# A change to a kernel

A Trainium2 kernel in raw Bass. Each change is traced through the code before it is run; then its result is given, and at the end why.

## The inputs

From the reference program:

~~~python
D_MODEL = 1024
BATCH = 1
SEQ = 256
DEPTH = 1
EPS = 1e-6
NEG_INF = -1e30
FORCE_BONUS = 1e4
NSA_HEADS = 8
NSA_KV_GROUPS = 2
NSA_HPG = NSA_HEADS // NSA_KV_GROUPS
NSA_HEAD_DIM = 64
CMP_BLOCK = 32
CMP_STRIDE = 16
CMP_HIDDEN = 128
SEL_BLOCK = 64
SEL_TOPK = 16
N_LOCAL_FORCED = 2
WINDOW = 512
SEL_Q_CHUNK = 64
Q_BLOCK = 128
MLA_HEADS = 8
MLA_Q_LORA = 256
MLA_KV_LORA = 128
MLA_NOPE_DIM = 64
MLA_ROPE_DIM = 32
MLA_V_DIM = 64
ROPE_THETA = 10000.0
PEER_HEADS = 8
PEER_N_KEYS = 128
PEER_N_EXPERTS = PEER_N_KEYS * PEER_N_KEYS
PEER_QUERY_DIM = 256
PEER_TOPK = 16
PEER_TOKEN_CHUNK = 256
NSA_Q_W = NSA_HEADS * NSA_HEAD_DIM
NSA_KV_W = NSA_KV_GROUPS * NSA_HEAD_DIM
NSA_GATE_W = 3 * NSA_HEADS
MLA_OUT_W = MLA_HEADS * MLA_V_DIM
IN_SPLITS = (NSA_Q_W, NSA_KV_W, NSA_KV_W, NSA_KV_W, NSA_KV_W, NSA_KV_W, NSA_KV_W, NSA_GATE_W,
             MLA_Q_LORA, MLA_KV_LORA, MLA_ROPE_DIM, D_MODEL, D_MODEL)
IN_WIDTH = sum(IN_SPLITS)
~~~

The reference program's inputs, by name, type and shape:

~~~text
x: float32 [1, 256, 1024]
positions: int32 [1, 256]
norm1_g: float32 [1, 1024]
w_in: float32 [1, 1024, 3768]
nsa_cmp_pos_k: float32 [1, 32, 64]
nsa_cmp_w1_k: float32 [1, 2048, 128]
nsa_cmp_w2_k: float32 [1, 128, 64]
nsa_cmp_pos_v: float32 [1, 32, 64]
nsa_cmp_w1_v: float32 [1, 2048, 128]
nsa_cmp_w2_v: float32 [1, 128, 64]
mla_q_norm_g: float32 [1, 256]
mla_kv_norm_g: float32 [1, 128]
mla_w_uq: float32 [1, 256, 768]
mla_w_ukv: float32 [1, 128, 1024]
w_branch_nsa: float32 [1, 512, 1024]
w_branch_mla: float32 [1, 512, 1024]
w_out: float32 [1, 1024, 1024]
norm2_g: float32 [1, 1024]
peer_w_query: float32 [1, 1024, 2048]
peer_sub_keys_1: float32 [1, 128, 128]
peer_sub_keys_2: float32 [1, 128, 128]
peer_expert_down: float32 [1, 16384, 1024]
peer_expert_up: float32 [1, 16384, 1024]
norm_f_g: float32 [1024]
~~~

## The kernel

This version passes the check below. Parts that the changes do not touch are left out, as marked.

~~~python
from contextlib import ExitStack
import numpy as np
import concourse.bass as bass
from concourse import mybir
F32 = mybir.dt.float32
U32 = mybir.dt.uint32
I32 = mybir.dt.int32
ALU = mybir.AluOpType
ACT = mybir.ActivationFunctionType
AXX = mybir.AxisListType.X
P = 128
DM = 1024
# ... lines 13 to 16 left out
NH = 8
# ... lines 18 to 20 left out
NK = 128
TOP = 16
EPS = 1e-6
NEG = -1e30
LOWEST = -3e38
GELU_C = 0.044715
GELU_S = float(np.sqrt(2.0 / np.pi))
RING = 8
SLOTS = TOP
STEPS = 2 * NH
LAST = STEPS - 1
DIAGS = SLOTS
LAG = 5
PICKS = 4
ADDED = (1, 3, 5, 7, 9, 11)
HALVED = (13, 14, 15)
WEIGHED = [k for k in range(SLOTS) if k not in ADDED + HALVED]
TAIL = STEPS * SLOTS - SLOTS - LAG
# ... lines 39 to 43 left out
class Steps:
    def __init__(self, eng, sem):
        self.eng, self.sem, self.n, self.turn = eng, sem, 0, 0
    def link(self, ins):
        ins.then_inc(self.sem, 1)
        self.n += 1
        self.eng.wait_ge(self.sem, self.turn + self.n)
    def mark(self, ins):
        ins.then_inc(self.sem, 1)
        self.n += 1
    def wait(self):
        self.eng.wait_ge(self.sem, self.turn + self.n)
def bc(ap, dims):
    return bass.AP(ap.tensor, ap.offset, [list(ap.ap[0])] + [list(d) for d in dims])
def up_place(n):
    if n < TAIL:
        return False, n % RING, n // RING + 1
    i = n - TAIL
    turn, i = i // (2 * RING), i % (2 * RING)
    if i % 2:
        return True, i // 2, STEPS * SLOTS // RING + 1 + turn
    slot = (TAIL + i // 2) % RING
    return False, slot, (TAIL + i // 2) // RING + 1 + turn
def block_program(nc, a, out):
    ctx = ExitStack()
    with ctx:
# ... lines 70 to 80 left out
        pool_bd = sb("pool_bd", 6400)
# ... lines 82 to 87 left out
        io16 = sb("io16", 16)
# ... lines 89 to 116 left out
        S_sb = [in_q(2, 256) for _ in range(2)]
        P_sb = [in_q(2, 256) for _ in range(2)]
        PT_sb = [in_q(512) for _ in range(2)]
        o_nsa = [in_q(512) for _ in range(2)]
# ... lines 121 to 137 left out
        w1 = [in_w(16, P) for _ in range(2)]
        kvc = [in_w(256) for _ in range(2)]
        kk = [[in_w(256) for _ in range(2)] for _ in range(2)]
        blk = [in_w(16, 32) for _ in range(2)]
        mla_tok = in_w(2, MLA_W)
        ropt = [in_w(12, 16) for _ in range(2)]
# ... lines 144 to 151 left out
        ring_up = view(region_w, 4096, RING, 1024)
        at[0] = 0
        def in_b(*dims):
            v = view(pool_bd, at[0], *dims)
            at[0] += int(np.prod(dims))
            return v
        qT = in_b(4, 256)
        keyT = [in_b(256) for _ in range(2)]
        val = [in_b(2, P) for _ in range(2)]
        qnT = in_b(4, 256)
        knT = in_b(4, 256)
        vml = in_b(2, 512)
        peT = in_b(3, 256)
        VBD = in_b(512)
# ... lines 166 to 168 left out
        maskC = sb("maskC", 32)
        blkmask = sb("blkmask", 8)
        PTc = sb("PTc", 256)
        coef = sb("coef", 64)
        sums = sb("sums", 56)
        mxs = sb("mxs", 8)
        assert at[0] <= 6400, at[0]
        at[0] = 0
        q_tok = in_b(256)
        q_T = in_b(256)
        top_v = in_b(2, TOP)
        top_if = in_b(2, TOP)
        scrap = in_b(256)
        cand = in_b(256)
        scrap2 = in_b(256)
        hot = in_b(512)
        ts_v = in_b(TOP)
# ... lines 186 to 192 stand in the diff
        d_stat = in_b(16)
        assert at[0] <= 5376
        top_i = sb("top_i", 32, U32)
        pos_i = sb("pos_i", 16, U32)
        ab_i = sb("ab_i", 32, U32)
        chosen = [sb(f"chosen{b}", TOP, U32) for b in range(PICKS)]
        pos_i32 = sb("pos_i32", 2, I32)
        x_in = [sem(f"x_in{t}") for t in range(2)]
        win_in = [sem(f"win_in{b}") for b in range(2)]
        win_q_in = sem("win_q_in")
        g1_in = sem("g1_in")
        vec_in, mla_w_in, cmp_w_in, g2_in, sk_sem, pos_in = (sem(n) for n in (
            "vec_in", "mla_w_in", "cmp_w_in", "g2_in", "sk_sem", "pos_in"))
        wbn_in, wbm_in, wo_in, wq_in, gf_in = (sem(n) for n in ("wbn_in", "wbm_in", "wo_in", "wq_in", "gf_in"))
        wq01_in = sem("wq01_in")
        kk_in = sem("kk_in")
        id_ready, mask_ready, const_ready = sem("id_ready"), sem("mask_ready"), sem("const_ready")
# ... lines 210 to 231 left out
        mg_mm, mg_cp, wo_mm, h_ready = sem("mg_mm"), sem("mg_cp"), sem("wo_mm"), sem("h_ready")
        ssq2, xt2_mm, xt2_cp, back_mm = sem("ssq2"), sem("xt2_mm"), sem("xt2_cp"), sem("back_mm")
        q_mm, q_cp, qt_mm, qt_cp, key_mm = (sem(n) for n in ("q_mm", "q_cp", "qt_mm", "qt_cp", "key_mm"))
        qd_cp = sem("qd_cp")
        keys_read, top_ready, exp_ready, soft_ready = (sem(n) for n in ("keys_read", "top_ready", "exp_ready", "soft_ready"))
        chosen_ready = sem("chosen_ready")
        dn_in = [sem(f"dn_in{r}") for r in range(RING)]
        up_in = [sem(f"up_in{r}") for r in range(RING)]
        dn_used, up_used = sem("dn_used"), sem("up_used")
        poly_ready, tanh_ready, cof_ready, diag_ready = (sem(n) for n in ("poly_ready", "tanh_ready", "cof_ready", "diag_ready"))
# ... lines 242 to 245 left out
        own_dve, own_act, own_pool = sem("own_dve"), sem("own_act"), sem("own_pool")
        UNITS = [(kind, t, j) for kind in ("sel", "win", "mla") for t in range(2) for j in range(4)]
# ... lines 248 to 269 left out
        def tile_of(s):
            return s // NH
        def expert_bank(s, half):
            return 2 * tile_of(s) + half
# ... lines 274 to 281 left out
        RSTD, GELU_C2, GELU_S1, HALF = 18, 36, 38, 40
        def per_token(what, t):
            return stat[:, what + t:what + t + 1]
        cols = [slice(half * 512, (half + 1) * 512) for half in range(2)]
        def up_row(n, at=slice(0, DM)):
            low, slot, _ = up_place(n)
# ... lines 288 to 293 left out
        def _(sp):
# ... lines 295 to 353 left out
        def _(pool):
# ... lines 355 to 360 left out
            def rstd(dst, src, n):
                own.link(pool.tensor_scalar(out=dst, in0=src, scalar1=1.0 / n, scalar2=EPS, op0=ALU.mult, op1=ALU.add))
# ... lines 363 to 367 left out
            for j in range(16):
                pool.memset(ang[:, 0, j:j + 1], float(np.float32(10000.0) ** np.float32(-2.0 * j / ROPE)))
            own.link(pool.iota(io16[:, :], [[1, 16]], base=0, channel_multiplier=0, allow_small_or_imprecise_dtypes=True))
# ... lines 371 to 407 left out
            own.link(pool.affine_select(out=blkmask[:, :], in_=blkmask[:, :], compare_op=ALU.is_ge, fill=0.0, base=15,
                                        pattern=[[16, 8]], channel_multiplier=-1))
            pool.engine_nop().then_inc(mask_ready, 1)
            def rstd_h(t):
                pool.wait_ge(ssq2, 2 * t + 2)
                own.link(pool.tensor_tensor(out=stat[:, 16 + t:17 + t], in0=stat[:, 32 + 2 * t:33 + 2 * t],
                                            in1=stat[:, 33 + 2 * t:34 + 2 * t], op=ALU.add))
                of_h = per_token(RSTD, t)
                own.link(rstd(of_h, stat[:, 16 + t:17 + t], DM))
                pool.tensor_scalar(out=per_token(GELU_C2, t), in0=of_h, scalar1=of_h, scalar2=GELU_C, op0=ALU.mult, op1=ALU.mult).then_inc(rstd2, 1)
                pool.tensor_scalar(out=per_token(GELU_S1, t), in0=of_h, scalar1=GELU_S, scalar2=None, op0=ALU.mult).then_inc(rstd2, 1)
                pool.tensor_scalar(out=per_token(HALF, t), in0=of_h, scalar1=0.5, scalar2=None, op0=ALU.mult).then_inc(rstd2, 1)
            rstd_h(0)
            def gather(row, arrived, table, k, s):
                pool.indirect_dma_start(
                    out=row, out_offset=None, in_=table,
# ... lines 424 to 435 stand in the diff
            def up(n):
                s, k = n // SLOTS, n % SLOTS
                low, slot, turn = up_place(n)
                if n >= TAIL + 2 * RING:
                    pool.wait_ge(up_used, n - 2 * RING + 1)
                elif low:
                    pool.wait_ge(dn_used, (STEPS - 1) * SLOTS + RING + slot + 1)
                elif n >= TAIL:
                    pool.wait_ge(up_used, TAIL - RING + (n - TAIL) // 2 + 1)
# ... lines 445 to 465 stand in the diff
                if n == 10 * SLOTS:
                    pool.wait_ge(ssq3, 1)
                    rstd(stat[:, 26:27], stat[:, 24:25], DM).then_inc(rstd3, 1)
                up(n)
                for _ in range(2):
                    if done <= n + SLOTS + LAG and done < STEPS * SLOTS:
                        down(done)
                        done += 1
            pool.wait_ge(ssq3, 2)
            own.link(pool.tensor_scalar(out=stat[:, 25:26], in0=stat[:, 29:30], scalar1=DM * EPS, scalar2=None, op0=ALU.add))
            pool.wait_ge(ssq3, 3)
            own.link(pool.tensor_scalar(out=stat[:, 27:28], in0=stat[:, 28:29], scalar1=stat[:, 25:26], scalar2=1.0 / DM,
                                        op0=ALU.add, op1=ALU.mult))
            pool.tensor_tensor(out=stat[:, 27:28], in0=stat[:, 27:28], in1=stat[:, 63:64], op=ALU.pow).then_inc(rstd3, 1)
        @block.scalar
        def _(act):
# ... lines 482 to 485 left out
            act.activation(gt[:, 1, DM:2 * DM], xs[:, 1, :], ACT.Square, accum_out=stat[:, 1:2]).then_inc(ssq[1], 1)
# ... lines 487 to 502 left out
            for t in range(2):
                act.activation(rope[:, t, 0:8, :], mla_tok[:, t, 0:256].rearrange("p (a b) -> p a b", a=8), ACT.Square,
                               accum_out=stat[:, 4 + 2 * t:5 + 2 * t]).then_inc(ssq_mla, 1)
                act.activation(rope[:, t, 8:12, :], mla_tok[:, t, 256:384].rearrange("p (a b) -> p a b", a=4), ACT.Square,
                               accum_out=stat[:, 5 + 2 * t:6 + 2 * t]).then_inc(ssq_mla, 1)
# ... lines 508 to 520 left out
            mla_scale = float(np.float32(QKW ** -0.5))
# ... lines 522 to 543 left out
            done = 2
            for n, (kind, t, j) in enumerate(UNITS):
# ... lines 546 to 549 left out
                for e, h in enumerate(heads(kind, j)):
                    at_sum = (n // 4) * 8 + h
                    act.activation(P_sb[n % 2][:, e, 0:K], S_sb[n % 2][:, e, 0:K], ACT.Exp,
                                   bias=mxs[:, 4 * (n % 2) + 2 + e:4 * (n % 2) + 3 + e],
                                   accum_out=sums[:, at_sum:at_sum + 1]).then_inc(p_ready, 1)
                while KC * (done + 1) <= gate_upto(n - 1):
                    gate_tanh(act, done)
                    done += 1
            while done < 8:
                gate_tanh(act, done)
                done += 1
# ... lines 561 to 564 left out
            def mergedT_copy(t):
                for half in range(2):
                    act.wait_ge(mg_mm, 2 * t + half + 1)
                    copy(xTv[:, 4 * half:4 * half + 4, tok_rows[t]],
                         banks[mg_bank(t, half)][:, :].rearrange("p (a b) -> p a b", a=4), 0.5).then_inc(mg_cp, 1)
            def square_h(t):
                for half in range(2):
                    act.wait_ge(h_ready, 2 * t + half + 1)
                    at_sum = 32 + 2 * t + half
                    act.activation(mla_gate(t, half), xs[:, t, cols[half]], ACT.Square, accum_out=stat[:, at_sum:at_sum + 1]).then_inc(ssq2, 1)
# ... lines 575 to 582 left out
            def back_copy():
                for half in range(2):
                    act.wait_ge(back_mm, half + 1)
                    own.mark(copy(xn1[:, cols[half]], banks[xt2_bank(1, half)][:, :]))
            def fill_xn1():
                own.wait()
                act.wait_ge(dn_used, NH * SLOTS)
# ... lines 590 to 596 left out
                copy(q_tok, banks[6][:, 0:256]).then_inc(q_cp, 1)
            def queryT_copy(p):
                act.wait_ge(qt_mm, p)
                copy(q_T, banks[6][:, 256:512]).then_inc(qt_cp, 1)
            def softmax_exp(p):
                act.wait_ge(top_ready, p + 1)
                act.activation(soft[p % 2], ts_v, ACT.Exp, bias=d_stat[:, 0:1], scale=per_token(RSTD, tile_of(p)),
                               accum_out=d_stat[:, 1:2]).then_inc(exp_ready, 1)
            def gelu_tanh(s):
                act.wait_ge(poly_ready, s + 1)
                act.activation(gel[:, 1, :], gel[:, 0, :], ACT.Tanh, scale=per_token(GELU_S1, tile_of(s))).then_inc(tanh_ready, 1)
            def diagonal(k, s):
                if k == 0:
                    act.wait_ge(cof_ready, s + 1)
                if s > 0:
                    act.wait_ge(up_used, (s - 1) * SLOTS + k + 1)
                act.activation(diag[:, k, :], ident[:, :], ACT.Copy, scale=cof[s % 2][:, k:k + 1]).then_inc(diag_ready, 1)
# ... lines 614 to 622 stand in the diff
            queryT_copy(2)
            gelu_tanh(0)
            for s in range(LAST):
                for k in range(SLOTS):
                    if s == NH - 4 and k == SLOTS - 1:
                        scaledT_copy(1)
                        back_copy()
                    diagonal(k, s)
                if s == 0:
                    query_copy(3)
                    queryT_copy(3)
                    square_h(1)
                if s == NH + 1:
                    act.wait_ge(hy_ready, 1)
                    act.activation(gt[:, 1, 0:DM], xs[:, 0, :], ACT.Square, accum_out=stat[:, 24:25]).then_inc(ssq3, 1)
                if s + 2 < STEPS:
                    softmax_exp(s + 2)
                if s + 4 < STEPS:
# ... lines 641 to 645 left out
            for k in WEIGHED:
                diagonal(k, LAST)
            for nth, k in enumerate(HALVED):
                diagonal(k, LAST)
            for half in (1, 0):
                act.wait_ge(hy_ready, 3 - half)
                act.activation(gt[:, 1, cols[half]], xs[:, 1, cols[half]], ACT.Square,
                               accum_out=stat[:, 28 + half:29 + half]).then_inc(ssq3, 1)
# ... lines 654 to 657 left out
        def _(dve):
# ... lines 659 to 661 left out
            dve.tensor_tensor_reduce(out=gt[:, 0, DM:2 * DM], in0=xs[:, 0, :], in1=xs[:, 0, :], scale=1.0, scalar=0.0,
                                     op0=ALU.mult, op1=ALU.add, accum_out=stat[:, 0:1]).then_inc(ssq[0], 1)
# ... lines 664 to 667 left out
            for n in range(4):
                t, half = n // 2, n % 2
                dve.wait_ge(xt_mm, n + 1)
                dve.tensor_tensor(out=xTv[:, 4 * half:4 * half + 4, tok_rows[t]],
                                  in0=banks[2 + n % 2][:, :].rearrange("p (a b) -> p a b", a=4),
                                  in1=bc(g1c[:, 4 * half:4 * half + 1], [[1, 4], [0, P]]), op=ALU.mult).then_inc(xt_cp, 1)
# ... lines 674 to 689 left out
            c2 = float(np.float32(two_pi - c1))
            c3 = float(two_pi - c1 - c2)
            magic = 12582912.0
            link(dve.tensor_scalar(out=ang[:, 1, :], in0=ang[:, 4, :], scalar1=float(1.0 / two_pi), scalar2=None, op0=ALU.mult))
            link(dve.tensor_scalar(out=ang[:, 1, :], in0=ang[:, 1, :], scalar1=magic, scalar2=None, op0=ALU.add))
            link(dve.tensor_scalar(out=ang[:, 1, :], in0=ang[:, 1, :], scalar1=magic, scalar2=None, op0=ALU.subtract))
            for c in (c1, c2, c3):
                link(dve.scalar_tensor_tensor(out=ang[:, 4, :], in0=ang[:, 1, :], scalar=-c, in1=ang[:, 4, :], op0=ALU.mult, op1=ALU.add))
            link(dve.tensor_scalar(out=ang[:, 3, :], in0=ang[:, 4, :], scalar1=float(np.pi / 2), scalar2=None, op0=ALU.add))
            link(dve.tensor_scalar(out=ang[:, 2, :], in0=ang[:, 3, :], scalar1=float(np.pi), scalar2=two_pi, op0=ALU.is_gt, op1=ALU.mult))
# ... lines 700 to 702 left out
            for t in range(2):
                dve.wait_ge(mt_mm, t + 1)
                dve.tensor_tensor(out=mlaT[:, :, tok_rows[t]], in0=banks[2 + t][:, 0:384].rearrange("p (a b) -> p a b", a=3),
                                  in1=bc(gmc[:, 0:1], [[1, 3], [0, P]]), op=ALU.mult).then_inc(mt_cp, 1)
            dve.wait_ge(kk_in, 8 * 16)
            dve.wait_ge(mask_ready, 17)
            for v in range(2):
                for g in range(2):
                    dve.tensor_tensor(out=blk[v][:, :, 16 * g:16 * g + 15],
                                      in0=bc(kk[v][g][:, 0:1], [[2, 16], [16, 15]]),
                                      in1=bc(pos_row[:, v, 0:1], [[1, 16], [0, 15]]), op=ALU.add).then_inc(blk_ready, 1)
# ... lines 714 to 716 left out
            for t in range(2):
                src = bc(mla_tok[:, t, 384:385], [[0, 4], [1, ROPE]])
# ... lines 719 to 725 left out
                cos = bc(trig[:, 0, t, 0:1], [[0, 12], [1, 16]])
                sin = bc(trig[:, 1, t, 0:1], [[0, 12], [1, 16]])
# ... lines 728 to 734 left out
                dve.tensor_tensor(out=x2, in0=x2, in1=ropt[0], op=ALU.add).then_inc(own_dve, 1)
# ... lines 736 to 744 left out
            link(dve.tensor_scalar(out=cmpw[:, 1, :], in0=cmpw[:, 1, :], scalar1=GELU_C, scalar2=1.0, op0=ALU.mult, op1=ALU.add))
            dve.tensor_tensor(out=cmpw[:, 1, :], in0=cmpw[:, 1, :], in1=cmpw[:, 0, :], op=ALU.mult).then_inc(hid_u, 1)
            dve.wait_ge(hid_t, 1)
            link(dve.scalar_tensor_tensor(out=cmpw[:, 3, :], in0=cmpw[:, 2, :], scalar=1.0, in1=cmpw[:, 0, :], op0=ALU.add, op1=ALU.mult))
            link(dve.tensor_scalar(out=cmpw[:, 4, :], in0=cmpw[:, 3, :], scalar1=0.5, scalar2=None, op0=ALU.mult))
            dve.tensor_copy(hvrep.rearrange("p (g j n) -> p g j n", g=2, j=4),
                            bc(cmpw[:, 4, 32:33], [[16, 2], [0, 4], [1, 16]])).then_inc(hid_ready, 1)
            dve.wait_ge(kc_cp, 1)
            dve.tensor_tensor(out=VBD.rearrange("p (h d) -> p h d", h=NH), in0=bc(banks[2][:, 64:65], [[0, NH], [1, HD]]),
                              in1=bc(blkmask[:, 0:1], [[1, NH], [0, HD]]), op=ALU.mult).then_inc(vbd_ready, 1)
            dve.wait_ge(a_cp, 10)
            link(dve.tensor_scalar(out=nsag[:, :], in0=nsag[:, :], scalar1=0.5, scalar2=0.5, op0=ALU.mult, op1=ALU.add))
            def heads_scaled(dst, src, scal):
                return dve.tensor_tensor(out=dst.rearrange("p (h d) -> p h d", h=NH), in0=src.rearrange("p (h d) -> p h d", h=NH),
                                         in1=bc(scal, [[1, NH], [0, HD]]), op=ALU.mult)
            for t in range(2):
# ... lines 761 to 763 left out
                link(dve.tensor_tensor(out=sc, in0=banks[t][:, 0:P], in1=biasC[:, t * P:(t + 1) * P], op=ALU.add))
                link(dve.tensor_reduce(out=coef[:, 32:40], in_=sc3, axis=AXX, op=ALU.max))
                dve.tensor_tensor(out=sc3, in0=sc3, in1=bc(coef[:, 32:33], [[1, NH], [0, 16]]), op=ALU.subtract).then_inc(sc_max, 1)
                dve.wait_ge(sc_max, t + 1)
            for t in range(2):
                sc3 = Sc[:, t * P:(t + 1) * P].rearrange("p (h n) -> p h n", h=NH)
                dve.wait_ge(sc_exp, t + 1)
                link(dve.tensor_tensor(out=sc3, in0=sc3, in1=bc(maskC[:, 16 * t:16 * t + 1], [[0, NH], [1, 16]]), op=ALU.mult))
                dve.engine_nop().then_inc(pc_ready, 1)
                cc = coef[:, 8 * t:8 * t + 8]
                link(dve.tensor_reduce(out=cc, in_=sc3, axis=AXX, op=ALU.add))
# ... lines 775 to 784 left out
            def combine(gi):
                kind, t, _ = UNITS[4 * gi]
# ... lines 787 to 795 left out
                dve.tensor_tensor(out=o_nsa[t], in0=o_nsa[t], in1=o_tmp, op=ALU.add).then_inc(o_done, 1)
                dve.wait_ge(o_done, gi + 1)
            N = len(UNITS)
            for n in range(N + 3):
# ... lines 800 to 806 left out
                if n < N:
# ... lines 808 to 812 left out
                    for e, h in enumerate(heads(kind, j)):
                        bias = maskM[:, t * P:t * P + K] if kind == "mla" else biasN[:, h, t * P:t * P + K]
                        m = 4 * (n % 2) + e
                        dve.tensor_tensor_reduce(out=S_sb[n % 2][:, e, 0:K], in0=banks[e][:, 0:K], in1=bias,
                                                 scale=1.0, scalar=LOWEST, op0=ALU.add, op1=ALU.max, accum_out=mxs[:, m:m + 1]).then_inc(own_dve, 1)
# ... lines 818 to 824 left out
            def gated(t, n):
                dve.wait_ge(y_mm, 4 * t + n + 1)
                part = gt[:, t, n * 512:(n + 1) * 512]
                dve.scalar_tensor_tensor(out=part, in0=part, scalar=1.0, in1=banks[y_bank(t, n)][:, :], op0=ALU.add,
                                         op1=ALU.mult).then_inc(y_used, 1)
            def merge(t, half):
                dve.wait_ge(y_used, 4 * t + half + 3)
                part = gt[:, t, cols[half]]
                dve.tensor_tensor(out=part, in0=part, in1=mla_gate(t, half), op=ALU.add).then_inc(merged, 1)
            def residual(t, half):
                dve.wait_ge(wo_mm, 2 * t + half + 1)
                part = xs[:, t, cols[half]]
                dve.tensor_tensor(out=part, in0=part, in1=banks[wo_bank(t, half)][:, :], op=ALU.add).then_inc(h_ready, 1)
            def scaledT_copy(half):
                dve.wait_ge(xt2_mm, half + 1)
                dve.tensor_tensor(out=oTv[:, 4 * half:4 * half + 4, tok_rows[0]],
                                  in0=banks[xt2_bank(0, half)][:, :].rearrange("p (a b) -> p a b", a=4),
                                  in1=bc(g2c[:, 4 * half:4 * half + 1], [[1, 4], [0, P]]), op=ALU.mult).then_inc(xt2_cp, 1)
# ... lines 843 to 848 left out
            for half in range(2):
                residual(0, half)
                scaledT_copy(half)
            def top16(*searches):
                for values, index, src, scratch in searches:
                    own.mark(dve.max(values[:, 0:8], src))
                yield
                own.wait()
                for values, index, src, scratch in searches:
                    own.mark(dve.match_replace(scratch, values[:, 0:8], src, LOWEST))
                for values, index, src, scratch in searches:
                    own.mark(dve.max_index(index[:, 0:8], values[:, 0:8], src))
                yield
                own.wait()
                for values, index, src, scratch in searches:
                    own.mark(dve.max(values[:, 8:16], scratch))
                yield
                own.wait()
                for values, index, src, scratch in searches:
                    own.mark(dve.max_index(index[:, 8:16], values[:, 8:16], scratch))
                yield
            def highest(p):
                t = tile_of(p)
# ... lines 872 to 929 stand in the diff
                                    banks[7][:, half * NK:(half + 1) * NK], scrap[:, half * NK:(half + 1) * NK])
                                   for half in range(2)])
                own.wait()
                dve.tensor_copy(top_if.rearrange("p a b -> p (a b)"), top_i[:, :]).then_inc(keys_read, 1)
                own.mark(dve.tensor_tensor(out=cand.rearrange("p (a b) -> p a b", a=TOP), in0=bc(top_v[:, 0, 0:1], [[1, TOP], [0, TOP]]),
                                           in1=bc(top_v[:, 1, 0:1], [[0, TOP], [1, TOP]]), op=ALU.add))
                yield
                own.wait()
                if p > 0:
                    dve.wait_ge(exp_ready, p)
                yield from top16((ts_v, pos_i, cand, scrap2))
                own.wait()
                highest(p)
                own.mark(dve.tensor_scalar(out=ab_i[:, 0:TOP], in0=pos_i[:, :], scalar1=4, scalar2=None, op0=ALU.logical_shift_right))
                own.mark(dve.tensor_scalar(out=ab_i[:, TOP:2 * TOP], in0=pos_i[:, :], scalar1=15, scalar2=None, op0=ALU.bitwise_and))
                yield
                own.wait()
                own.mark(dve.tensor_copy(ab_f.rearrange("p a b -> p (a b)"), ab_i[:, :]))
                yield
                own.wait()
                hot4 = hot.rearrange("p (h a b) -> p h a b", h=2, a=TOP)
                own.mark(dve.tensor_tensor(out=hot4, in0=bc(ab_f[:, 0, 0:1], [[TOP, 2], [1, TOP], [0, TOP]]),
                                           in1=bc(io16[:, 0:1], [[0, 2], [0, TOP], [1, TOP]]), op=ALU.is_equal))
                yield
                own.wait()
                dve.wait_ge(keys_read, p + 1)
                own.mark(dve.tensor_tensor(out=hot4, in0=hot4, in1=bc(top_if[:, 0, 0:1], [[TOP, 2], [0, TOP], [1, TOP]]), op=ALU.mult))
                yield
                own.wait()
                own.mark(dve.tensor_reduce(out=r12.rearrange("p h a -> p (h a)"), in_=hot.rearrange("p (q b) -> p q b", b=TOP), axis=AXX, op=ALU.add))
                yield
                own.wait()
                if p >= PICKS:
                    dve.wait_ge(up_used, (p - PICKS + 1) * SLOTS)
                dve.scalar_tensor_tensor(out=chosen[p % PICKS][:, :], in0=r12[:, 0, :], scalar=float(NK), in1=r12[:, 1, :],
                                         op0=ALU.mult, op1=ALU.add).then_inc(chosen_ready, 1)
                yield
            CHOOSE_TURNS = 15
            AHEAD = 7
            def softmax(p):
                dve.wait_ge(exp_ready, p + 1)
                link(dve.reciprocal(d_stat[:, 2:3], d_stat[:, 1:2]))
                link(dve.tensor_scalar(out=soft[p % 2], in0=soft[p % 2], scalar1=d_stat[:, 2:3],
                                       scalar2=per_token(HALF, tile_of(p)), op0=ALU.mult, op1=ALU.mult))
            def dot(k, s):
# ... lines 975 to 987 stand in the diff
            def add_y(t, half):
                part = xs[:, t, cols[half]]
                return dve.tensor_tensor(out=part, in0=part, in1=banks[2 * t + half][:, :], op=ALU.add)
            def add_row(k, at=slice(0, DM)):
                arrived, count = up_landed(LAST * SLOTS + k)
                dve.wait_ge(arrived, count)
                return dve.scalar_tensor_tensor(out=xs[:, 1, at], in0=up_row(LAST * SLOTS + k, at), scalar=cof[1][:, k:k + 1],
                                                in1=xs[:, 1, at], op0=ALU.mult, op1=ALU.add)
            def norm_f(t, at=slice(0, DM)):
                dve.scalar_tensor_tensor(out=xs[:, t, at], in0=xs[:, t, at], scalar=stat[:, 26 + t:27 + t], in1=gfb[:, at],
# ... lines 998 to 1027 stand in the diff
                        own.mark(add_y(0, 1))
                        own.wait()
                        dve.engine_nop().then_inc(hy_ready, 1)
                    if s == NH + 4 and k == 8:
# ... lines 1032 to 1043 stand in the diff
            dve.wait_ge(up_used, LAST * SLOTS + len(WEIGHED))
            link(add_y(1, 1))
            for k in HALVED[:-1]:
                link(add_row(k, cols[1]))
            add_row(HALVED[-1], cols[1]).then_inc(hy_ready, 1)
            dve.wait_ge(half_used, 1)
            add_y(1, 0).then_inc(hy_ready, 1)
            dve.wait_ge(hy_ready, 2)
            dve.tensor_tensor(out=out1(1), in0=xs[:, 1, cols[1]], in1=gfb[:, cols[1]], op=ALU.mult).then_inc(hg_ready, 1)
            dve.wait_ge(hy_ready, 3)
            link(dve.tensor_tensor(out=out1(0), in0=xs[:, 1, cols[0]], in1=gfb[:, cols[0]], op=ALU.mult))
            dve.wait_ge(rstd3, 2)
            dve.tensor_scalar(out=out1(0), in0=out1(0), scalar1=stat[:, 27:28], scalar2=None,
                              op0=ALU.mult).then_inc(out_ready, 1)
        @block.tensor
        def _(pe):
            idn = ident[:, :]
# ... lines 1061 to 1179 left out
            for t in range(2):
                if t == 1:
                    pe.wait_ge(pe_cp, 1)
                for h in range(NH):
# ... lines 1184 to 1186 left out
                    if h == 3:
                        own.mark(last)
                        gate_step(GATE_HID + 2 + t)
                        own.wait()
# ... lines 1191 to 1220 left out
            def turn(n):
# ... lines 1222 to 1225 left out
                elif n == 1:
# ... lines 1227 to 1260 left out
            for n in range(N + 3):
# ... lines 1262 to 1269 left out
                for rest in work:
                    rest()
# ... lines 1272 to 1293 left out
            def w_out_part(t, half, ks):
                pe.wait_ge(mg_cp, 2 * t + max(ks) // 4 + 1)
# ... lines 1296 to 1316 left out
            def query(p):
                t, head = tile_of(p), p % NH
# ... lines 1319 to 1331 left out
            def key_scores(p):
                pe.wait_ge(qt_cp, p + 1)
                if not isinstance(p, int) or p > 0:
                    pe.wait_ge(keys_read, p)
                for half in range(2):
                    last = mm(banks[7][:, half * P:(half + 1) * P], q_T[:, half * P:(half + 1) * P], skT[:, half * P:(half + 1) * P])
                last.then_inc(key_mm, 1)
            def weigh(k, s, start=False, stop=(), nth=None):
                pe.wait_ge(diag_ready, s * SLOTS + (k if nth is None else nth) + 1)
                n = s * SLOTS + k
# ... lines 1342 to 1346 left out
            def weigh_half(k, nth, stop):
                pe.wait_ge(diag_ready, LAST * SLOTS + nth + 1)
                n = LAST * SLOTS + k
                arrived, count = up_landed(n)
                pe.wait_ge(arrived, count)
                return mm(banks[expert_bank(LAST, 0)][:, :], diag[:, k, :], up_row(n, cols[0]), False, stop)
# ... lines 1353 to 1380 left out
            key_scores(0)
            back(0, xn_in)
            branch(1, 0)
            branch(1, 1)
            query(1)
            branch(1, 2)
            queryT(1)
            branch(1, 3)
            key_scores(1)
            for half in range(2):
                mergedT(1, half)
            pe.wait_ge(y_used, 8)
            for ks in (range(4), range(4, 8)):
                for half in range(2):
                    w_out_part(1, half, ks)
            pe.wait_ge(wq_in, 16)
# ... lines 1397 to 1403 stand in the diff
                for half in range(2):
                    last = mm(banks[2 * t + half][:, :], diag[:, k, :], ring_up[:, k % RING, cols[half]], False, False)
                last.then_inc(up_used, 1)
            def query_turn(t, head, p):
                pe.wait_ge(xt2_cp, 2 * t + 2)
                pe.wait_ge(q_cp, p - 1)
                for k in range(KC):
                    last = mm(banks[6][:, 0:256], oTv[:, k, tok_rows[t]], wq[:, k, bass.ds(head * 256, 256)], k == 0, k == KC - 1)
                last.then_inc(q_mm, 1)
            def step_turn(t, s, ask=None, ahead=0):
                for n in range(SLOTS):
                    k = (n + ahead) % SLOTS
                    at_step = s - 1 if n + ahead < 0 else s + 1 if n + ahead >= SLOTS else s
                    weigh_turn(t, k, at_step)
                    if ask is not None:
                        if k == 5:
# ... lines 1420 to 1424 left out
            for k in range(SLOTS - 1):
# ... lines 1426 to 1445 left out
            weigh(SLOTS - 1, NH - 1, stop=(0, 1))
# ... lines 1447 to 1449 left out
            with pe.Fori(NH + 4, LAST - 1) as i:
                step_turn(1, i, ahead=1)
            for k in range(1, SLOTS):
                weigh(k, LAST - 1)
            for nth, k in enumerate(WEIGHED):
                weigh(k, LAST, stop=(1,) if k == WEIGHED[-1] else (), nth=nth)
# ... lines 1456 to 1464 left out
def kernel(**inputs):
    import concourse.bacc as bacc
    from concourse.bass_utils import run_bass_kernel_spmd as run
# ... lines 1468 to 1479 left out
~~~

## The check

Each version is built for the chip and then run in the instruction-level simulator with its race detector on. The run must end, and the outputs must be finite and agree with the reference within bounds. A version can fail by a data race, a semaphore race, a deadlock, NaN or inf, wrong values, a read of memory that it has not written, or a refusal by the build. The simulator fills memory that was never written with NaN and refuses most reads of bytes that still belong to an earlier tile. The race detector takes semaphore waits and drains, with what follows from them, as order. Queue order serves between TensorE's matmuls and transposes, except in the row-tile case below; on another engine it does not order a compute instruction's write after an earlier compute instruction's read, whatever the distance. It also counts as data races, when nothing orders them, two engines on one PSUM bank and 32-partition quadrant, reads included; two matmuls from different row tiles of one tiling mode into one bank and quadrant; and two Pool instructions in which different Q7 cores both read or both write the same 16 partitions, the cores being counted from each operand's start partition. A wait on an engine's compute instruction covers its earlier compute instructions. Most reads of SBUF or PSUM bytes last written under another tensor's name are refused, padding included.

## Change 1, to the kernel above

~~~diff
--- before.py
+++ after.py
@@ -186,7 +186,7 @@
         ab_f = in_b(2, TOP)
         r12 = in_b(2, TOP)
         soft = [in_b(TOP) for _ in range(2)]
-        hdn = in_b(TOP)
+        hdn = [in_b(TOP) for _ in range(2)]
         gel = in_b(3, TOP)
         cof = [in_b(TOP) for _ in range(2)]
         diag = in_b(DIAGS, P)
@@ -424,12 +424,10 @@
                     in_offset=bass.IndirectOffsetOnAxis(ap=chosen[s % PICKS][:, k:k + 1], axis=0)).then_inc(arrived, 16)
             def down(n):
                 s, k = n // SLOTS, n % SLOTS
-                if n == 0:
-                    pool.wait_ge(chosen_ready, 1)
-                elif n == RING:
-                    pool.wait_ge(chosen_ready, 2)
+                if s < 2 and k % 8 == 0:
+                    pool.wait_ge(chosen_ready, n // 8 + 1)
                 elif k == 0:
-                    pool.wait_ge(chosen_ready, s + 2)
+                    pool.wait_ge(chosen_ready, s + 3)
                 if n >= RING:
                     pool.wait_ge(dn_used, n - RING + 1)
                 gather(ring_dn[k % RING], dn_in[k % RING], a["expert_down"], k, s)
@@ -445,21 +443,21 @@
                 elif n >= RING:
                     pool.wait_ge(up_used, n - RING + 1)
                 gather(up_row(n), up_landed(n)[0], a["expert_up"], k, s)
-            for n in range(14):
+            for n in range(13):
                 if n == RING // 2:
                     pool.wait_ge(y_mm, 6)
                 down(n)
             pool.wait_ge(y_mm, 8)
             for n in range(4):
                 up(n)
-                down(14 + n)
-            for n in range(18, 22):
+                down(13 + n)
+            for n in range(17, 20):
                 down(n)
             pool.wait_ge(wo_mm, 4)
             for n in range(4, RING):
                 up(n)
-                down(18 + n)
-            done = 18 + RING
+                down(16 + n)
+            done = 16 + RING
             for n in range(RING, STEPS * SLOTS):
                 if n == SLOTS:
                     rstd_h(1)
@@ -614,9 +612,9 @@
             mergedT_copy(0)
             square_h(0)
             first_query_copy()
+            softmax_exp(0)
             query_copy(1)
             queryT_copy(1)
-            softmax_exp(0)
             mergedT_copy(1)
             softmax_exp(1)
             query_copy(2)
@@ -872,58 +870,86 @@
                 dve.wait_ge(rstd2, 3 * t + 3)
                 dve.tensor_scalar(out=d_stat[:, 0:1], in0=ts_v[:, 0:1], scalar1=-1.0, scalar2=per_token(RSTD, t),
                                   op0=ALU.mult, op1=ALU.mult).then_inc(top_ready, 1)
-            def decode(ranks, shift):
+            def decode(p, ranks, shift):
                 n = 1 << shift
                 ab3 = [v.rearrange("p (a b) -> p a b", a=2)[:, :, ranks] for v in (ab_i[:, :], ab_f.rearrange("p a b -> p (a b)"))]
                 own.mark(dve.tensor_scalar(out=ab_i[:, ranks], in0=pos_i[:, ranks], scalar1=shift, scalar2=None, op0=ALU.logical_shift_right))
                 own.mark(dve.tensor_scalar(out=ab_i[:, TOP + ranks.start:TOP + ranks.stop], in0=pos_i[:, ranks], scalar1=n - 1, scalar2=None,
                                            op0=ALU.bitwise_and))
-                own.wait()
-                link(dve.tensor_copy(ab3[1], ab3[0]))
+                yield
+                own.wait()
+                own.mark(dve.tensor_copy(ab3[1], ab3[0]))
+                yield
+                own.wait()
                 hot4 = hot[:, 0:2 * 8 * n].rearrange("p (h a b) -> p h a b", h=2, a=8)
-                link(dve.tensor_tensor(out=hot4, in0=bc(ab_f[:, 0, ranks.start:ranks.start + 1], [[TOP, 2], [1, 8], [0, n]]),
-                                       in1=bc(io16[:, 0:1], [[0, 2], [0, 8], [1, n]]), op=ALU.is_equal))
-                link(dve.tensor_tensor(out=hot4, in0=hot4, in1=bc(top_if[:, 0, 0:1], [[TOP, 2], [0, 8], [1, n]]), op=ALU.mult))
-                link(dve.tensor_reduce(out=r12[:, :, ranks], in_=hot4, axis=AXX, op=ALU.add))
-                dve.scalar_tensor_tensor(out=chosen[0][:, ranks], in0=r12[:, 0, ranks], scalar=float(NK), in1=r12[:, 1, ranks],
+                own.mark(dve.tensor_tensor(out=hot4, in0=bc(ab_f[:, 0, ranks.start:ranks.start + 1], [[TOP, 2], [1, 8], [0, n]]),
+                                           in1=bc(io16[:, 0:1], [[0, 2], [0, 8], [1, n]]), op=ALU.is_equal))
+                yield
+                own.wait()
+                own.mark(dve.tensor_tensor(out=hot4, in0=hot4, in1=bc(top_if[:, 0, 0:1], [[TOP, 2], [0, 8], [1, n]]), op=ALU.mult))
+                yield
+                own.wait()
+                own.mark(dve.tensor_reduce(out=r12[:, :, ranks], in_=hot4, axis=AXX, op=ALU.add))
+                yield
+                own.wait()
+                dve.scalar_tensor_tensor(out=chosen[p][:, ranks], in0=r12[:, 0, ranks], scalar=float(NK), in1=r12[:, 1, ranks],
                                          op0=ALU.mult, op1=ALU.add).then_inc(chosen_ready, 1)
-            def choose_first():
+                yield
+            def choose_by_eight(p):
                 best, rest = slice(0, 8), slice(8, 16)
                 keys = [banks[7][:, half * NK:(half + 1) * NK] for half in range(2)]
                 left = [scrap[:, half * NK:(half + 1) * NK] for half in range(2)]
                 index = [top_i[:, half * TOP:(half + 1) * TOP] for half in range(2)]
                 top_i3 = top_i[:, :].rearrange("p (a b) -> p a b", a=2)
-                dve.wait_ge(key_mm, 1)
+                dve.wait_ge(key_mm, p + 1)
                 for half in range(2):
                     own.mark(dve.max(top_v[:, half, best], keys[half]))
+                yield
                 own.wait()
                 few = cand[:, 0:64]
                 own.mark(dve.tensor_tensor(out=few.rearrange("p (a b) -> p a b", a=8), in0=bc(top_v[:, 0, 0:1], [[1, 8], [0, 8]]),
                                            in1=bc(top_v[:, 1, 0:1], [[0, 8], [1, 8]]), op=ALU.add))
                 for half in range(2):
                     own.mark(dve.max_index(index[half][:, best], top_v[:, half, best], keys[half]))
-                own.wait()
+                yield
+                own.wait()
+                if p > 0:
+                    dve.wait_ge(exp_ready, p)
                 own.mark(dve.tensor_copy(top_if[:, :, best], top_i3[:, :, best]))
-                link(dve.max(ts_v[:, best], few))
-                link(dve.max_index(pos_i[:, best], ts_v[:, best], few))
-                decode(best, 3)
+                own.mark(dve.max(ts_v[:, best], few))
+                yield
+                own.wait()
+                own.mark(dve.max_index(pos_i[:, best], ts_v[:, best], few))
+                yield
+                own.wait()
+                yield from decode(p, best, 3)
                 for half in range(2):
                     own.mark(dve.match_replace(left[half], top_v[:, half, best], keys[half], LOWEST))
+                yield
                 own.wait()
                 for half in range(2):
                     own.mark(dve.max(top_v[:, half, rest], left[half]))
+                yield
                 own.wait()
                 for half in range(2):
                     own.mark(dve.max_index(index[half][:, rest], top_v[:, half, rest], left[half]))
-                link(dve.tensor_tensor(out=cand.rearrange("p (a b) -> p a b", a=TOP), in0=bc(top_v[:, 0, 0:1], [[1, TOP], [0, TOP]]),
-                                       in1=bc(top_v[:, 1, 0:1], [[0, TOP], [1, TOP]]), op=ALU.add))
+                own.mark(dve.tensor_tensor(out=cand.rearrange("p (a b) -> p a b", a=TOP), in0=bc(top_v[:, 0, 0:1], [[1, TOP], [0, TOP]]),
+                                           in1=bc(top_v[:, 1, 0:1], [[0, TOP], [1, TOP]]), op=ALU.add))
+                yield
+                own.wait()
                 dve.tensor_copy(top_if[:, :, rest], top_i3[:, :, rest]).then_inc(keys_read, 1)
-                link(dve.match_replace(scrap2, ts_v[:, best], cand, LOWEST))
-                link(dve.max(ts_v[:, rest], scrap2))
-                highest(0)
-                link(dve.max_index(pos_i[:, rest], ts_v[:, rest], scrap2))
-                dve.wait_ge(keys_read, 1)
-                decode(rest, 4)
+                own.mark(dve.match_replace(scrap2, ts_v[:, best], cand, LOWEST))
+                yield
+                own.wait()
+                own.mark(dve.max(ts_v[:, rest], scrap2))
+                yield
+                own.wait()
+                highest(p)
+                own.mark(dve.max_index(pos_i[:, rest], ts_v[:, rest], scrap2))
+                yield
+                own.wait()
+                dve.wait_ge(keys_read, p + 1)
+                yield from decode(p, rest, 4)
             def choose(p):
                 dve.wait_ge(key_mm, p + 1)
                 yield from top16(*[(top_v[:, half, :], top_i[:, half * TOP:(half + 1) * TOP],
@@ -975,13 +1001,15 @@
                 dve.wait_ge(dn_in[k % RING], (2 * s + k // RING + 1) * 16)
                 row = ring_dn[k % RING]
                 dve.tensor_tensor_reduce(out=row, in0=xn_ps[:, :], in1=row, scale=1.0, scalar=0.0,
-                                         op0=ALU.mult, op1=ALU.add, accum_out=hdn[:, k:k + 1]).then_inc(dn_used, 1)
+                                         op0=ALU.mult, op1=ALU.add, accum_out=hdn[s % 2][:, k:k + 1]).then_inc(dn_used, 1)
+            def polynomial(s):
+                dve.wait_ge(dn_used, (s + 1) * SLOTS)
+                dots = hdn[s % 2]
+                link(dve.scalar_tensor_tensor(out=gel[:, 0, :], in0=dots, scalar=per_token(GELU_C2, tile_of(s)), in1=dots, op0=ALU.mult, op1=ALU.mult))
+                dve.scalar_tensor_tensor(out=gel[:, 0, :], in0=gel[:, 0, :], scalar=1.0, in1=dots, op0=ALU.add, op1=ALU.mult).then_inc(poly_ready, 1)
             def coefficients(s):
-                dve.wait_ge(dn_used, (s + 1) * SLOTS)
-                link(dve.scalar_tensor_tensor(out=gel[:, 0, :], in0=hdn, scalar=per_token(GELU_C2, tile_of(s)), in1=hdn, op0=ALU.mult, op1=ALU.mult))
-                dve.scalar_tensor_tensor(out=gel[:, 0, :], in0=gel[:, 0, :], scalar=1.0, in1=hdn, op0=ALU.add, op1=ALU.mult).then_inc(poly_ready, 1)
                 dve.wait_ge(tanh_ready, s + 1)
-                link(dve.scalar_tensor_tensor(out=gel[:, 2, :], in0=gel[:, 1, :], scalar=1.0, in1=hdn, op0=ALU.add, op1=ALU.mult))
+                link(dve.scalar_tensor_tensor(out=gel[:, 2, :], in0=gel[:, 1, :], scalar=1.0, in1=hdn[s % 2], op0=ALU.add, op1=ALU.mult))
                 if s >= 2:
                     dve.wait_ge(diag_ready, (s - 1) * SLOTS)
                 dve.tensor_tensor(out=cof[s % 2], in0=gel[:, 2, :], in1=soft[s % 2], op=ALU.mult).then_inc(cof_ready, 1)
@@ -998,30 +1026,42 @@
                                          op0=ALU.mult, op1=ALU.mult).then_inc(out_ready, 1)
             dve.wait_ge(q_mm, 2)
             dve.tensor_copy(q_T[:, P:2 * P], first_qT[1]).then_inc(qd_cp, 1)
-            choose_first()
+            for _ in choose_by_eight(0):
+                pass
             for n in range(2):
                 gated(1, n)
-            softmax(0)
             picking = None
             for s in range(STEPS):
                 if tile_of(s) != tile_of(s - 1) or s == 0:
                     dve.wait_ge(xn_in, 2 * tile_of(s) + 2)
-                if s < 2:
-                    picking = choose(s + 1)
                 for k in range(SLOTS):
                     dot(k, s)
-                    if s >= 2 and k == SLOTS - AHEAD:
-                        picking = choose(s + 2) if s + 2 < STEPS else None
-                    if s == 1 and k == SLOTS - AHEAD:
-                        picking = choose(3)
+                    if s > 0 and k == 0:
+                        coefficients(s - 1)
+                        softmax(s)
+                    if s == 1 and k == 0:
+                        for half in range(2):
+                            residual(1, half)
                     if s == 0 and k in (3, 5):
                         half = (k - 3) // 2
                         gated(1, 2 + half)
                         merge(1, half)
-                    if picking is not None and (s > 0 or k > 2):
+                    if s == 0 and k == 5:
+                        softmax(0)
+                        picking = choose_by_eight(1)
+                    if s == 1 and k == 0:
+                        picking = choose(2)
+                    if s >= 1 and k == SLOTS - AHEAD:
+                        picking = choose(s + 2) if s + 2 < STEPS else None
+                    if picking is not None:
                         next(picking, None)
-                        if s < 2 and k < CHOOSE_TURNS // 2 + 4 - 3 * s:
+                        if s < 2 and k < SLOTS - AHEAD or s == 0:
                             next(picking, None)
+                        if s == 0 and k < 9:
+                            next(picking, None)
+                    if s == 0 and k == SLOTS - 1:
+                        for _ in picking:
+                            pass
                     if s == NH + 1 and k == 8:
                         dve.wait_ge(up_used, NH * SLOTS)
                         own.mark(add_y(0, 0))
@@ -1032,12 +1072,8 @@
                         dve.wait_ge(gf_in, 16)
                         dve.wait_ge(rstd3, 1)
                         norm_f(0)
-                coefficients(s)
-                if s + 1 < STEPS:
-                    softmax(s + 1)
-                if s == 0:
-                    for half in range(2):
-                        residual(1, half)
+                polynomial(s)
+            coefficients(LAST)
             dve.wait_ge(cof_ready, LAST + 1)
             for k in ADDED:
                 link(add_row(k))
@@ -1397,7 +1433,6 @@
             query(2)
             queryT(2)
             key_scores(2)
-            pe.wait_ge(mg_cp, 4)
             def weigh_turn(t, k, s):
                 pe.wait_ge(diag_ready, s * SLOTS + k + 1)
                 pe.wait_ge(up_in[k % RING], (2 * s + k // RING + 1) * 16)
~~~

### Trace

**Step 1. The hunks.**
- `hdn` becomes two `TOP`-wide views in `pool_bd`; later views move up 16 words.
- Pool `down`: new `chosen_ready` thresholds.
- Pool prologue: 13, 4, 3 and 4 downs, then `done = 16 + RING`.
- ACT: `softmax_exp(0)` precedes `query_copy(1)`.
- DVE: `decode` and `choose_by_eight(p)` become generators, used for p = 0 and 1; they touch bank 7, `cand`, `scrap`, `ts_v`, `pos_i`, `top_if`, `r12`, `chosen[p]`.
- DVE: `polynomial(s)` is split from `coefficients(s)`.
- The main loop moves `coefficients`, `softmax` and `residual(1, ...)` behind `dot(0, s)` of the next step; picking changes.
- PE: `pe.wait_ge(mg_cp, 4)` goes.

**Step 2. Space.** q_tok to ts_v: 256+256+32+32+256+256+256+512+16 = 1872 words. ab_f, r12, soft, hdn, gel, cof: 32+32+32+32+48+32 = 208, giving 2080. `diag` ends at 4128 and `d_stat` at 4144, below 5376. The extra words overlay `vml` (4096 to 5120), as `d_stat` did before; they are views of the same tensor, first used after the attention phase feeding the merge.

**Step 3. chosen_ready.** Increments: choose(0) gives 1, 2; choose(1) gives 3, 4; choose(2) gives 5. Waits: down(0) 1, down(8) 2, down(16) 3, down(24) 4, down(32) = 2+3 = 5, down(240) 18. Total increments are 4+14 = 18. `up(16)` is issued after down(24), so all of `chosen[1]` is ready. Downs 16 to 23 read only columns 0 to 7. Exact.

**Step 4. Pool prologue.** Downs 0..12, then 13..16 with up 0..3, then 17..19, then 20..23 with up 4..7; `done` is 24. No number is skipped. down(16) needs `dn_used` 9 and chosen_ready 3. Can DVE give both without later Pool work? Dots 0..15 need downs 0..15, already issued, and the first half of choose(1) needs `key_mm` 2 and `exp_ready` 1, neither from Pool's later lines. wo_mm 4 needs merge(1, 1) at k = 5, which needs down(5) only. up(8) needs `up_used` 1, hence `coefficients(0)`, which follows dot(0, 1), which needs down(16), already issued.

**Step 5. Pool at n = 16.** Iterations n = 8..12 issue downs 24..33, n = 13..15 issue 34..36. down(36) needs `dn_used` 29, dot(12, 1). Then `rstd_h(1)` waits ssq2 4, from square_h(1), from residual(1) at step 1, k = 0: earlier than dot(12, 1). From n = 12 the down numbers equal the earlier schedule's, since both are capped by n + 21. choose(3) still begins at step 1, k = 9. The position of key_scores(3) on PE is not shown, but its moved predecessor `coefficients(0)` is done at k = 0.

**Step 6. Inside choose_by_eight.** Is any producer read without a wait? top_v best → wait → few and max_index → wait → top_if copy and max into ts_v → wait → pos_i → wait → decode. `cand` is rewritten in full only after both readers of `few` were waited on. The `keys_read` copy is not marked, but `dve.wait_ge(keys_read, p + 1)` precedes the second decode, and bank 7's readers (`match_replace`) were waited on before it. The `chosen` write reads `r12` unmarked; a later marked instruction waited through `own.wait()` covers it before choose(2) rewrites `r12`. For p = 1 `ts_v` is rewritten after `exp_ready` 1, protecting exp(0)'s read. These orders hold.

**Step 7. Picking counts.** In step 0 the generator is drained at k = 15. In step 1 choose(2) has 15 yields; k = 0..8 gives 18 calls, finishing before choose(3) replaces it at k = 9. Later, k = 9..15 gives 7 and k = 0..7 gives 8 in the next step: 15.

**Step 8. d_stat and soft.** Can exp(p+1) overwrite `d_stat[:, 1:2]` before softmax(p) reads it? exp(p+1) waits for highest(p+1), turn 10, at step p, k = 2 for p ≥ 2. softmax(p) runs at step p, k = 0, linked. For p = 0, softmax(0) precedes the creation of choose(1); for p = 1, softmax(1) precedes choose(2). ACT writes soft[p%2] after the diagonals of p-2, which waited on that cof. Ordered.

**Step 9. hdn, gel, cof.** dot(k, s) writes `hdn[s % 2]`; its last reader, `coefficients(s-2)`, was linked in step s-1. dot(0, s) before `coefficients(s-1)` writes the other buffer, so its move is covered. polynomial(s) rewrites gel 0 after `tanh_ready` s was waited on. gelu_tanh(0) is in front of ACT's loop. The lines placing later tanh calls are left out; coefficients(s) previously waited for the same call before step s+1, so meeting it one dot later adds no dependency on that dot. The final `coefficients(LAST)` follows `polynomial(LAST)`.

**Step 10. ACT order at the start.** softmax_exp(0) waits top_ready 1, from choose(0). That needs `key_mm` 1 and q_mm 2, the second already waited on before choosing. ACT's query_copy(1) is not among its prerequisites. No cycle.

**Step 11. Removed mg_cp wait.** `w_out_part(1, half, range(4, 8))` waits for 2 + 7 // 4 + 1 = 4 on the same sequencer earlier. The removed line repeated it.

**Step 12. residual(1) later.** It reads wo_bank(1, half) after `coefficients(0)`, as before, so the step 0 weighing already ran beside it. The transposes of tile 1 need its h. The bank numbers are left out.

**Step 13. Tile change, s = 8.** DVE waits xn_in 4 before dot(0, 8), and `coefficients(7)` now stands behind that dot. Does xn_in 4 depend on cof(7)? `fill_xn1` is on ACT, waiting `dn_used` 128, which all the dots of step 7 give. Its call lies in the omitted lines 641 to 645 or nearby. Called after the diagonals of step 7, it would close a cycle; called at step 6, before those diagonals, it would not. The back copy at `s == NH - 4` prepares xn1 early. The printed lines show no cycle, so this stays an open risk.

**Step 14. Step 10.** Pool at n = 160 waits ssq3 1, behind diag(9) and `coefficients(9)` at step 10, k = 0. dot(0, 10) needs down(160), issued by about n = 139. At that wait Pool has issued downs to 180, gated by dot(12, 10). No loop.

**Step 15. Weighing.** Nothing printed yields a fault. The riskiest new access is dot(0, s) ahead of `coefficients(s-1)`, closed by `accum_out=hdn[s % 2][:, k:k + 1]`. The remaining doubt is the unseen place of `fill_xn1`, which could make a deadlock. The forecast is a pass.

Verdict before the run: it passes the check (chance of passing: 80 in 100).

### Result

The version passed the check. It also gave the right result on a Trainium2 chip.

## Why change 1 passed

A near version failed with a data race:

~~~text
RaceCondition: Single-core race (core 0)
READ(pool_bd) without proper synchronization with prior op WRITE(pool_bd) which is Activation instruction #115, but this READ is only synchronized with Activation instructions through #112.
Prior Instruction I-2667 : ACT Activation wait:S[top_ready]>=2 out=[dt.float32@pool_bd_set+1952:[[6400, 128], [1, 16]], dt.float32@pool_bd_set+4129:[[6400, 128], [1, 1]]] in=[dt.float32@pool_bd_set+1856:[[6400, 128], [1, 16]], dt.float32@pool_bd_set+4128:[[6400, 128], [1, 1]], dt.float32@stat_set+18:[[64, 128], [1, 1]], 0] func=ActivationFunctionType.Exp  update:S[exp_ready]++1
[cut]
~~~

From that version to this one:

~~~diff
--- before.py
+++ after.py
@@ -1048,4 +1048,5 @@
                         merge(1, half)
                     if s == 0 and k == 5:
+                        softmax(0)
                         picking = choose_by_eight(1)
                     if s == 1 and k == 0:
@@ -1062,5 +1063,4 @@
                         for _ in picking:
                             pass
-                        softmax(0)
                     if s == NH + 1 and k == 8:
                         dve.wait_ge(up_used, NH * SLOTS)
~~~

All softmax sums share one word: `softmax_exp` writes `accum_out=d_stat[:, 1:2]`, and `softmax(p)` reads it in `dve.reciprocal(d_stat[:, 2:3], d_stat[:, 1:2])` after `dve.wait_ge(exp_ready, p + 1)`. That wait proves exp(p) is done but does not hold exp(p+1) back. Only DVE order does: exp(p+1) waits for `top_ready` p + 2, which `highest(p+1)` raises. `softmax(p)` must therefore come before `highest(p+1)`.

Here `softmax(0)` stands directly before `picking = choose_by_eight(1)` at k = 5. The links in `softmax` finish its read before `highest(1)`, turn 16 of 22, reached at k = 10.

The near version called `softmax(0)` at k = 15, after the generator was drained. The message's writer waits for `top_ready` 2 and writes +1952 and +4129. Recounted, these are `soft[1]` and `d_stat[:, 1:2]`, so it is exp(1). The reader is not printed, but only `softmax(0)` moved, and the reciprocal is its one read of either range. The message has it covered through Activation #112, three short of exp(1) at #115. By ACT's order, with two copies in `mergedT_copy(1)` between, #112 is `queryT_copy(1)`, which `key_mm` 2 covers; `exp_ready` 1 reaches only exp(0) before it. It could also take exp(1)'s sum. The near version's effect on a chip is not run.

The rule comes from the code's semaphores and the message. For later p, `softmax(s)` runs at k = 0 and `highest(s+1)` at k = 2; for p = 1, `softmax(1)` precedes `picking = choose(2)`.

The trace in hindsight. The forecast was right. Step 8 decided it: it named `d_stat[:, 1:2]` and closed the case with "softmax(0) precedes the creation of choose(1)", the order that the near version broke. Step 15 ranked the `hdn` access as riskiest; its closing line holds too.

Step 5 is false in "From n = 12 the down numbers equal the earlier schedule's". At n = 12 this version issues downs 32 and 33, the earlier one only 33. Both then stand at 34, so they agree from n = 13. The conclusion stands.

Step 13 rested on left-out lines for the place of `fill_xn1`; the pass settles that no cycle exists there. Steps 5, 9 and 12 also leaned on left-out lines (`key_scores(3)`, the later tanh calls, the bank numbers), and the check found no fault there.

To carry over. When a consumer is moved relative to a software-pipelined producer that reuses one scratch word, check that it still runs before the signal that releases the next writer. A wait for its own producer's completion does not hold the next one back.
